# A change to a kernel

A Trainium2 kernel in Tile for eight cores. Each change is traced through the code before it is run; then its result is given, and at the end why.

## The inputs

From the reference program:

~~~python
D_MODEL = 1024
BATCH = 1
SEQ = 256
DEPTH = 2
CHUNK = 64
N_MIXERS = 2
CONV_WIDTH = 31
HGRN_EXPAND = 128
HGRN_HEADS = D_MODEL // HGRN_EXPAND
HEAD_K = HGRN_EXPAND
HEAD_V = D_MODEL // HGRN_HEADS
FFN_DIM = 2816
N_EXPERTS = 8
TOP_K = 2
EXPERT_DIM = 3584
N_EVEN = (DEPTH + 1) // 2
N_ODD = DEPTH // 2
EPS = 1e-6
kernel_name = "hybrid_conformer_hgrn2_moe_trunk"
_drawn_inputs = setup_float32
def setup_float32(seed: int = 0) -> dict:
    key = jax.random.key(0)
    ks = jax.random.split(key, 24)
    d, f32 = D_MODEL, jnp.float32
    def nrm(k, shape, fan_in, scale=1.0):
        return jax.random.normal(k, shape, f32) * (scale * fan_in ** -0.5)
    def gain(k, shape):
        return 1.0 + 0.05 * jax.random.normal(k, shape, f32)
    def bias(k, shape):
        return 0.02 * jax.random.normal(k, shape, f32)
    return {
        "x": jax.random.normal(ks[0], (BATCH, SEQ, d), f32),
        "norm_g": gain(ks[1], (DEPTH, 4, d)),
        "conv_w_in": nrm(ks[2], (N_EVEN, d, 2 * d), d),
        "conv_b_in": bias(ks[3], (N_EVEN, 2 * d)),
        "conv_dw_w": nrm(ks[4], (N_EVEN, CONV_WIDTH, d), CONV_WIDTH),
        "conv_dw_b": bias(ks[5], (N_EVEN, d)),
        "conv_ln_g": gain(ks[6], (N_EVEN, d)),
        "conv_ln_b": bias(ks[7], (N_EVEN, d)),
        "conv_w_out": nrm(ks[8], (N_EVEN, d, d), d),
        "conv_b_out": bias(ks[9], (N_EVEN, d)),
        "hgrn_w_in": nrm(ks[10], (N_ODD, d, 4 * d), d),
        "hgrn_lower_bounds": 0.5 * jax.random.normal(ks[11], (DEPTH, d), f32),
        "hgrn_norm_g": gain(ks[12], (N_ODD, HEAD_V)),
        "hgrn_w_out": nrm(ks[13], (N_ODD, d, d), d),
        "ffn_w_gu": nrm(ks[14], (N_EVEN, d, 2 * FFN_DIM), d),
        "ffn_w_down": nrm(ks[15], (N_EVEN, FFN_DIM, d), FFN_DIM),
        "moe_router": nrm(ks[16], (N_ODD, d, N_EXPERTS), d),
        "moe_w_gu": nrm(ks[17], (N_ODD, N_EXPERTS, d, 2 * EXPERT_DIM), d),
        "moe_w_down": nrm(ks[18], (N_ODD, N_EXPERTS, EXPERT_DIM, d), EXPERT_DIM),
    }
def setup_float32(seed=0):
    import zlib
    import numpy as np
    out = dict(_drawn_inputs(seed))
    spreads = {}
    factors = {}
    for name, (base, spread) in spreads.items():
        noise = np.random.default_rng([zlib.crc32(name.encode()), seed]).standard_normal(out[name].shape)
        drawn = base * np.exp(spread * noise) if base else spread * noise
        out[name] = __import__('jax').numpy.asarray(drawn.astype(out[name].dtype))
    for name, factor in factors.items():
        out[name] = (out[name] * factor).astype(out[name].dtype)
    return out
def setup_inputs():
    return {k: jnp.asarray(v).astype(jnp.bfloat16) for k, v in setup_float32(0).items()}
~~~

## The kernel

This version passes the check below. Parts that the changes do not touch are left out, as marked.

~~~python
import numpy as np
import concourse.bass as bass
from concourse import mybir
ALL = ("core_a", "core_b", "hbm")
BF = mybir.dt.bfloat16
FH = mybir.dt.float16
F32 = mybir.dt.float32
AF = mybir.ActivationFunctionType
OP = mybir.AluOpType
LNEXP = "natural_log_exp_and_others"
SILU = "silu_and_others"
GROUPS = [list(range(8))]
EPS = 1e-6
TAPS = [w for i in range(13) for w in ((i, 18 + i) if i < 13 else ())] + list(range(13, 18))
T = 256
TL = 32
C = 128
# ... lines 18 to 29 left out
def kernel(tc, ins, outs):
    nc = tc.nc
    V, S, G, PE, SP = nc.vector, nc.scalar, nc.gpsimd, nc.tensor, nc.sync
    def gate(dma, inst):
        a, b = _raw(dma), _raw(inst)
        tc.add_manual_dep(a, b.name, mybir.DependencyInfo(mybir.DependencyClass.Sync, mybir.DependencyReason.DATA), reason="pace the weight loads")
    def paced(inst, loads):
        for o, a in loads:
            gate(SP.dma_start(out=o, in_=a), inst)
    def bcast(dst, src, kind, pattern):
        with tc.collective(replica_groups=GROUPS, shared_outs=[dst], sems=1) as cc:
            (r,) = cc.sems
            inc = cc.remote_dma_broadcast_einops(dst, src, remote_sem=r, **{kind: pattern})
            cc.wait_inc(r, inc, acquire=[dst])
            return cc.last_trigger
    pid = SP.partition_id()
    with (
        tc.sbuf_pool(name="per", bufs=1) as per,
        tc.psum_pool(name="ps", bufs=7) as psp,
        tc.psum_pool(name="pj", bufs=1) as pjp,
        tc.manual_schedule(),
    ):
        def ps(shape, dt=F32):
            return psp.tile(shape, dt, name="ps", tag="ps")
        identb = per.tile([128, 128], BF, name="identb")
        identh = per.tile([128, 128], FH, name="identh")
        identf = per.tile([128, 128], F32, name="identf")
        onesm = per.tile([128, 128], BF, name="onesm")
        ones1 = per.tile([128, 128], BF, name="ones1")
        onesh = per.tile([128, 128], BF, name="onesh")
        epst = per.tile([128, 1], F32, name="epst")
        iota_c = per.tile([128, C], F32, name="iota_c")
        triu = per.tile([128, 128], BF, name="triu")
# ... lines 63 to 66 left out
        G.memset(identf[:], 0.0)
        G.affine_select(out=identf[:], in_=identf[:], pattern=[[-1, 128]], compare_op=OP.not_equal, fill=1.0, base=0, channel_multiplier=1)
        pj = pjp.tile([128, 128], F32, name="pj")
        def fill(n):
            for _ in range(n):
                PE.matmul(pj[:], onesm[:], onesm[:], start=True, stop=True)
        vec = per.tile([128, 128], F32, name="vec")
        hT = per.tile([128, 8, TL], F32, name="hT")
        eid = per.tile([128, 1], F32, name="eid")
        etab = nc.inline_tensor(np.arange(8, dtype=np.float32).reshape(8, 1), name="etab")
        def gcol(l, n):
            c = (l * 4 + n) * 8
            return vec[:, c:c + 8].unsqueeze(2).to_broadcast([128, 8, TL])
        def rstd(out, mean_sq, n):
            tmp = (per.tile([128, TL], F32, name="rtmp", tag="rtmp") if n <= TL else big_tmp)
            S.activation(out=tmp[:, 0:n], in_=mean_sq, func=AF.Ln, bias=epst[:])
            return S.activation(out=out, in_=tmp[:, 0:n], func=AF.Exp, scale=-0.5)
        def v3(c):
            return vecb[:, c:c + 8].unsqueeze(2).to_broadcast([128, 8, TL])
        def tok(t, k, j=None):
            a = t[:, k] if j is None else t[:, k, 4 * j:4 * j + 4]
            return a.rearrange("p r t -> p (r t)")
        def flat(ap):
            return ap.rearrange("p a b -> p (a b)")
        gsrc = ins["moe_w_gu"][0, 0].rearrange("(m p) f -> p m f", p=128)
        dsrc = ins["moe_w_down"][0, 0].rearrange("(m p) f -> p m f", p=128)
        def gu_halves(tiles, j):
            return [(t[:, :, h * 512:(h + 1) * 512], gsrc[:, :, h * 3584 + i * 512:h * 3584 + (i + 1) * 512])
                    for i, t in ((j, tiles[j]),) for h in range(2)]
        wgu = [per.tile([128, 8, 1024], BF, name=f"wgu{j}") for j in range(4)]
        first = [l for j in range(4) for l in gu_halves(wgu, j)]
        with tc.sbuf_pool(name="early", bufs=1) as ea:
            wfg = ea.tile([128, 8, 704], BF, name="wfg")
            wfd = ea.tile([128, 3, 1024], BF, name="wfd")
            whi = ea.tile([128, 8, 512], BF, name="whi")
            who = ea.tile([128, 1024], BF, name="who")
            sg = ea.tile([128, T], F32, name="sg")
            hid = ea.tile([128, 3, T], FH, name="hid")
            tf, Fp, Rp, kk, qq, so, rcp, og, ro, big_tmp = [ea.tile([128, T], F32, name=n) for n in ("tf", "Fp", "Rp", "kk", "qq", "so", "rcp", "og", "ro", "bt")]
            qd, kd, osq = [ea.tile([128, T], BF, name=n) for n in ("qd", "kd", "osq")]
            vv = ea.tile([128, 2, 128], FH, name="vv")
            at = ea.tile([128, 3, 128], FH, name="at")
            on = ea.tile([128, T], FH, name="on")
            qls = {L: ea.tile([128, T // (2 * L), L], FH, name=f"ql{L}") for L in (16, 32, 64, 128)}
            kls = {L: ea.tile([128, T // (2 * L), L], FH, name=f"kl{L}") for L in (16, 32, 64, 128)}
            wout = ea.tile([128, 8, 1024], BF, name="wout")
            xt = ea.tile([128, 2, 1024], BF, name="xt")
            rows = ea.tile([128, 128], BF, name="rows")
            xo = ea.tile([TL, 1024], BF, name="xo")
            win = ea.tile([128, 8, 256], BF, name="win")
            diag = ea.tile([128, 31, 128], BF, name="diag")
            rowb = ea.tile([32, 128], BF, name="rowb")
            brow = ea.tile([1, 1024], BF, name="brow")
            cmask = ea.tile([128, 128], F32, name="cmask")
            V.memset(rows[96:128, :], 0.0)
            V.memset(rowb[:], 0.0)
            for j in range(2):
                SP.dma_start(out=xt[:, j, :], in_=ins["x"][0, j * 128:(j + 1) * 128, :])
            S.dma_start(out=rows[0:64, :], in_=ins["norm_g"][:].rearrange("l n (m p) -> (l n m) p", p=128))
            S.dma_start(out=rows[64:95, :], in_=ins["conv_dw_w"][0])
            S.dma_start(out=rows[95:96, :], in_=ins["conv_dw_b"][:])
            SP.dma_start(out=rows[96:98, :], in_=ins["conv_b_in"][:].rearrange("o (h c) -> (o h) c", h=2)[:, bass.ds(pid * 128, 128)])
            S.preload_act_table_set(LNEXP)
            for h in (1, 0):
                SP.dma_start(out=win[:, :, h * 128:(h + 1) * 128],
                             in_=ins["conv_w_in"][0].rearrange("(m p) c -> p m c", p=128)[:, :, bass.ds(pid * 128 + h * 1024, 128)])
            SP.dma_start(out=rowb[0:8, :], in_=ins["conv_ln_g"][0].rearrange("(m p) -> m p", p=128))
            SP.dma_start(out=rowb[8:16, :], in_=ins["conv_ln_b"][0].rearrange("(m p) -> m p", p=128))
            SP.dma_start(out=rowb[16:18, :], in_=ins["hgrn_lower_bounds"][:])
            SP.dma_start(out=rowb[18:19, :], in_=ins["hgrn_norm_g"][:])
            SP.dma_start(out=xo[:], in_=ins["x"][0, bass.ds(pid * TL, TL), :])
            SP.dma_start(out=wout[:], in_=ins["conv_w_out"][0].rearrange("(m p) c -> p m c", p=128))
            SP.dma_start(out=brow[:], in_=ins["conv_b_out"][:])
            SP.dma_start(out=eid[:], in_=etab[bass.ds(pid, 1), :].to_broadcast([128, 1]))
            wr = per.tile([128, 8, 8], BF, name="wr")
            SP.dma_start(out=wr[:], in_=ins["moe_router"][0].rearrange("(m p) e -> p m e", p=128))
            for h in range(2):
                SP.dma_start(out=wfg[:, :, h * 352:(h + 1) * 352],
                             in_=ins["ffn_w_gu"][0].rearrange("(m p) c -> p m c", p=128)[:, :, bass.ds(pid * 352 + h * 2816, 352)])
            SP.dma_start(out=wfd[:, 0:2, :], in_=ins["ffn_w_down"][0, 0:256, :].rearrange("(m p) c -> p m c", p=128))
            SP.dma_start(out=wfd[0:96, 2, :], in_=ins["ffn_w_down"][0, 256:352, :])
            ms = ea.tile([128, 2], F32, name="ms")
# ... lines 149 to 177 stand in the diff
                e.tensor_scalar(out=diag[:, w, :], in0=identb[:], scalar1=vec[:, 64 + w:65 + w], scalar2=0.5, op0=OP.mult, op1=OP.mult)
            V.tensor_scalar(out=sm[:, 0:1], in0=vec[:, 97:98], scalar1=0.5, scalar2=None, op0=OP.mult)
            for w in range(12):
                tap(V, w)
            for w in range(18, 31):
                tap(G, w)
            pa, pg = ps([128, T]), ps([128, T])
# ... lines 185 to 196 stand in the diff
            pvb = ps([128, 32], BF)
            PE.transpose(pvb[:], rowb[:], identb[0:32, 0:32])
            V.tensor_copy(out=vecb[:], in_=pvb[:])
            V.tensor_copy(out=sm[:, 6:7], in_=vecb[:, 18:19])
            V.tensor_tensor(out=sm[:, 1:2], in0=vecb[:, 17:18], in1=vecb[:, 16:17], op=OP.subtract)
            S.activation(out=sm[:, 2:3], in_=sm[:, 1:2], func=AF.Tanh, scale=0.5)
            S.preload_act_table_set(LNEXP)
            V.tensor_scalar(out=sm[:, 3:4], in0=sm[:, 2:3], scalar1=0.25, scalar2=0.75, op0=OP.mult, op1=OP.add)
            V.tensor_scalar(out=sm[:, 4:5], in0=sm[:, 2:3], scalar1=-0.25, scalar2=0.25, op0=OP.mult, op1=OP.add)
            V.tensor_scalar(out=sm[:, 5:6], in0=sm[:, 4:5], scalar1=-1.0, scalar2=None, op0=OP.mult)
            pc = ps([128, T])
            for i, w in enumerate(TAPS):
                PE.matmul(pc[:], diag[:, w, :], upad[:, w:w + T], start=(i == 0), stop=(i == 30))
            yc = ea.tile([128, T], FH, name="yc")
            e0 = V.tensor_scalar(out=yc[:], in0=pc[:], scalar1=vec[:, 95:96], scalar2=None, op0=OP.add)
            paced(e0, [(whi[:, :, h * 128:(h + 1) * 128], ins["hgrn_w_in"][0].rearrange("(m p) c -> p m c", p=128)[:, :, bass.ds(pid * 128 + h * 1024, 128)]) for h in range(4)]
                  + [(who[:], ins["hgrn_w_out"][0])])
            ya = per.tile([128, 8, TL], FH, name="ya")
            bcast(ya[:], yc[:], "rearrange", "R p (S t) -> S p R t")
            G.iota(iota_c[:], pattern=[[1, C]], base=0, channel_multiplier=0, allow_small_or_imprecise_dtypes=True)
            G.memset(triu[:], 1.0)
            G.affine_select(out=triu[:], in_=triu[:], pattern=[[1, 128]], compare_op=OP.is_gt, fill=0.0, base=0, channel_multiplier=-1)
            G.memset(cmask[:], 1.0)
            G.affine_select(out=cmask[:], in_=cmask[:], pattern=[[1, 128]], compare_op=OP.is_ge, fill=0.0, base=0, channel_multiplier=-1)
            px = ps([128, 8, TL], BF)
# ... lines 222 to 227 stand in the diff
            y0 = ea.tile([128, 8, TL], F32, name="y0")
            V.tensor_tensor(out=y0[:], in0=ya[:], in1=pm[:].unsqueeze(1).to_broadcast([128, 8, TL]), op=OP.subtract)
            ysq = ea.tile([128, 8, TL], BF, name="ysq")
# ... lines 231 to 236 stand in the diff
            rv = ea.tile([128, TL], F32, name="rv")
            rstd(rv[:], pvv[:], TL)
            V.tensor_tensor(out=yg[:], in0=yg[:], in1=rv[:].unsqueeze(1).to_broadcast([128, 8, TL]), op=OP.mult)
            V.tensor_tensor(out=yg[:], in0=yg[:], in1=v3(8), op=OP.add)
            S.preload_act_table_set(SILU)
            z = ea.tile([128, 8, TL], FH, name="z")
# ... lines 243 to 321 stand in the diff
                for k in range(8):
# ... lines 323 to 338 stand in the diff
            def grow(L):
                f, r = seg(Fp, L), seg(Rp, L)
                ns = T // (2 * L)
                tot2 = f[:, :, 1, L - 1:L].to_broadcast([128, ns, L])
                if L == 1:
                    V.tensor_copy(out=r[:, :, 0, :], in_=tot2)
                    V.memset(r[:, :, 1, :], 1.0)
                else:
                    V.tensor_tensor(out=r[:, :, 0, :], in0=r[:, :, 0, :], in1=tot2, op=OP.mult)
                tot1 = f[:, :, 0, L - 1:L].to_broadcast([128, ns, L])
                V.tensor_tensor(out=f[:, :, 1, :], in0=f[:, :, 1, :], in1=tot1, op=OP.mult)
            for L in (1, 2, 4):
                grow(L)
            f8, r8, c8 = seg(Fp, 8), seg(Rp, 8), seg(rcp, 8)
            V.tensor_scalar(out=c8[:, :, 0, :], in0=r8[:, :, 0, :], scalar1=1e-37, scalar2=None, op0=OP.max)
            V.tensor_scalar(out=c8[:, :, 1, :], in0=f8[:, :, 1, :], scalar1=1e-37, scalar2=None, op0=OP.max)
            V.reciprocal(out=rcp[:], in_=rcp[:])
            V.tensor_tensor(out=seg(kd, 8)[:, :, 0, :], in0=seg(kk, 8)[:, :, 0, :], in1=r8[:, :, 0, :], op=OP.mult)
            V.tensor_tensor(out=seg(kd, 8)[:, :, 1, :], in0=seg(kk, 8)[:, :, 1, :], in1=c8[:, :, 1, :], op=OP.mult)
            V.tensor_tensor(out=seg(qd, 8)[:, :, 0, :], in0=seg(qq, 8)[:, :, 0, :], in1=c8[:, :, 0, :], op=OP.mult)
            V.tensor_tensor(out=seg(qd, 8)[:, :, 1, :], in0=seg(qq, 8)[:, :, 1, :], in1=f8[:, :, 1, :], op=OP.mult)
            pA = ps([128, 3, 128])
            for j in range(2):
                PE.matmul(pA[:, j, :], kd[:, j * 128:(j + 1) * 128], qd[:, j * 128:(j + 1) * 128], start=True, stop=True)
            grow(8)
            for L in (16, 32, 64, 128):
                ql = qls[L]
                kl = kls[L]
                V.tensor_tensor(out=kl[:], in0=seg(kk, L)[:, :, 0, :], in1=seg(Rp, L)[:, :, 0, :], op=OP.mult)
                V.tensor_tensor(out=ql[:], in0=seg(qq, L)[:, :, 1, :], in1=seg(Fp, L)[:, :, 1, :], op=OP.mult)
                for s in range(T // (2 * L)):
                    s0 = 2 * L * s
                    j, o = s0 // 128, s0 % 128
                    if L == 128:
                        dst = pA[:, 2, :]
                    else:
                        dst = pA[o:o + L, j, o + L:o + 2 * L]
                    PE.matmul(dst, kl[:, s, :], ql[:, s, :], start=True, stop=True)
                if L < 128:
                    grow(L)
            V.memset(at[:, 0:2, :], 0.0)
            for j in range(2):
                V.copy_predicated(out=at[:, j, :], mask=cmask[:].bitcast(mybir.dt.uint32), data=pA[:, j, :])
            S.copy(out=at[:, 2, :], in_=pA[:, 2, :])
            pO = ps([128, T])
            PE.matmul(pO[:, 0:128], vv[:, 0, :], at[:, 0, :], start=True, stop=True)
            PE.matmul(pO[:, 128:256], vv[:, 0, :], at[:, 2, :], start=True, stop=False)
            PE.matmul(pO[:, 128:256], vv[:, 1, :], at[:, 1, :], start=False, stop=True)
            S.activation(out=osq[:], in_=pO[:], func=AF.Square)
            V.scalar_tensor_tensor(out=og[:], in0=pO[:], scalar=sm[:, 6:7], in1=so[:], op0=OP.mult, op1=OP.mult)
            pR = ps([128, T])
# ... lines 390 to 404 stand in the diff
                    PE.matmul(pl[:, j, :], tok(u3, k, j), wr[:, k, :], start=(k == 0), stop=(k == 7))
            lg = per.tile([128, 2, 8], F32, name="lg")
            V.tensor_copy(out=lg[:], in_=pl[:])
            mx = per.tile([128, 2, 8], F32, name="mx")
            mi = per.tile([128, 2, 8], mybir.dt.uint32, name="mi")
            for j in range(2):
                V.max(out=mx[:, j, :], in_=lg[:, j, :])
                V.max_index(out=mi[:, j, :], in_max=mx[:, j, :], in_values=lg[:, j, :])
            df = per.tile([128, 2], F32, name="df")
# ... lines 414 to 420 stand in the diff
            V.tensor_scalar(out=pw[:, :, 1], in0=pw[:, :, 0], scalar1=-0.5, scalar2=0.5, op0=OP.mult, op1=OP.add)
# ... lines 422 to 429 stand in the diff
            PE.matmul(pp[:, 1:2], triu[:], mkb[:, 1:2], start=False, stop=True)
            pos = per.tile([128, 2], F32, name="pos")
            V.tensor_copy(out=pos[:], in_=pp[:])
            Pm = per.tile([128, 2, C], FH, name="Pm")
# ... lines 434 to 444 stand in the diff
                for m in range(8):
                    PE.transpose(tp[:, m, :], tok(u3, m, j), identh[:])
                if j:
# ... lines 448 to 454 stand in the diff
                    m = q * 4 + mm
                    for j in range(2):
                        PE.matmul(p[:, mm, :], ut[:, j, m * 128:(m + 1) * 128], Pm[:, j, :], start=(j == 0), stop=(j == 1))
                if q:
                    V.tensor_copy(out=xe[:, 4 * q:4 * q + 4, :], in_=p[:])
                else:
                    S.copy(out=xe[:, 4 * q:4 * q + 4, :], in_=p[:])
            pt = ps([128, T], FH)
            for j in range(2):
                PE.transpose(pt[:, j * 128:(j + 1) * 128], Pg[:, j, :], identh[:])
            gsel = per.tile([128, T], FH, name="gsel")
            V.tensor_copy(out=gsel[:], in_=pt[:])
            he = per.tile([128, 28, C], BF, name="he")
            pY = [ps([128, 512]) for _ in range(2)]
            def down(j):
                for h in range(2):
                    PE.matmul(pY[h][:], he[:, j, :], wd[j // 4][:, j % 4, h * 512:(h + 1) * 512], start=(j == 0), stop=(j == 27))
            for j2 in range(14):
                p = ps([128, 4, C])
                for h in range(2):
                    for i in range(2):
                        j = 2 * j2 + i
                        for k in range(8):
                            PE.matmul(p[:, h * 2 + i, :], wgu[j // 4][:, k, h * 512 + (j % 4) * 128:h * 512 + (j % 4) * 128 + 128], xe[:, k, :], start=(k == 0), stop=(k == 7))
                sg = per.tile([128, 2, C], F32, name="sge", tag="sge", bufs=2)
                S.activation(out=sg[:], in_=p[:, 0:2, :], func=AF.Silu)
                V.tensor_tensor(out=he[:, 2 * j2:2 * j2 + 2, :], in0=sg[:], in1=p[:, 2:4, :], op=OP.mult)
# ... lines 482 to 493 stand in the diff
                PE.transpose(pf2[:, b, :], hf2[:, b].rearrange("p t g -> p (t g)"), identf[:])
            fo = per.tile([128, 256], BF, name="fo")
            V.tensor_copy(out=fo[:], in_=pf2[:].rearrange("p b c -> p (b c)"))
            fin = per.tile([128, 8, 256], BF, name="fin", tag="rsd")
            bcast(fin[:], fo[:], "repeat", "R p f -> S p R f")
            SP.dma_start(out=outs[0][0].flatten().rearrange("(r p f) -> p r f", r=8, p=128), in_=fin[:])
~~~

## The check

Each version is built for the chip and then run in the instruction-level simulator with its race detector on. The run must end, and the outputs must be finite and agree with the reference within bounds. A version can fail by a data race, a semaphore race, a deadlock, NaN or inf, wrong values, a read of memory that it has not written, or a refusal by the build. The simulator fills memory that was never written with NaN and refuses most reads of bytes that still belong to an earlier tile. Tile gives a tile its slot at its first write; tiles of one tag take their slots in the order in which the code first writes them, while other ready work may be reordered; a deadlock over slots is found when the kernel is built. The race detector takes semaphore waits and drains, with what follows from them, as order. Queue order serves between TensorE's matmuls and transposes, except in the row-tile case below; on another engine it does not order a compute instruction's write after an earlier compute instruction's read, whatever the distance. It also counts as data races, when nothing orders them, two engines on one PSUM bank and 32-partition quadrant, reads included; two matmuls from different row tiles of one tiling mode into one bank and quadrant; and two Pool instructions in which different Q7 cores both read or both write the same 16 partitions, the cores being counted from each operand's start partition. A wait on an engine's compute instruction covers its earlier compute instructions. Most reads of SBUF or PSUM bytes last written under another tensor's name are refused, padding included.

## Change 1, to the kernel above

~~~diff
--- before.py
+++ after.py
@@ -149,29 +149,29 @@
             rs = ea.tile([128, 2], F32, name="rs")
             junk = ea.tile([128, 1024], BF, name="junk")
             junk2 = ea.tile([128, 1024], BF, name="junk2")
-            xn = ea.tile([128, 2, 1024], FH, name="xn")
-            fill(30)
-            S.activation(out=junk[:], in_=xt[:, 0, :], func=AF.Square, scale=1.0 / 32.0, accum_out=ms[:, 0:1])
             V.tensor_copy(out=identb[:], in_=identf[:])
             V.tensor_copy(out=identh[:], in_=identf[:])
-            V.scalar_tensor_tensor(out=junk2[:], in0=xt[:, 1, :], scalar=1.0 / 1024.0, in1=xt[:, 1, :], op0=OP.mult, op1=OP.mult, accum_out=ms[:, 1:2])
-            for j in range(2):
-                rstd(rs[:, j:j + 1], ms[:, j:j + 1], 1)
-                V.tensor_scalar(out=xn[:, j, :], in0=xt[:, j, :], scalar1=rs[:, j:j + 1], scalar2=None, op0=OP.mult)
-            S.preload_act_table_set(SILU)
+            fill(22)
+            tps = [ps([128, 4, T], BF) for _ in range(2)]
+            for j in range(2):
+                for m in range(8):
+                    PE.transpose(tps[m % 2][:, m // 2, j * 128:(j + 1) * 128], xt[:, j, m * 128:(m + 1) * 128], identb[:])
             pv = ps([128, 128], BF)
             PE.transpose(pv[:], rows[:], identb[:])
+            S.activation(out=junk[:], in_=xt[:, 0, :], func=AF.Square, scale=1.0 / 32.0, accum_out=ms[:, 0:1])
+            V.scalar_tensor_tensor(out=junk2[:], in0=xt[:, 1, :], scalar=1.0 / 1024.0, in1=xt[:, 1, :], op0=OP.mult, op1=OP.mult, accum_out=ms[:, 1:2])
             V.tensor_copy(out=vec[:], in_=pv[:])
             xnT = ea.tile([128, 8, T], FH, name="xnT")
-            tps = [ps([128, 4, T], FH) for _ in range(2)]
-            for j in range(2):
-                for m in range(8):
-                    PE.transpose(tps[m // 4][:, m % 4, j * 128:(j + 1) * 128], xn[:, j, m * 128:(m + 1) * 128], identh[:])
-            for m in range(8):
-                if m % 2:
-                    S.activation(out=xnT[:, m, :], in_=tps[m // 4][:, m % 4, :], func=AF.Copy, scale=vec[:, m:m + 1])
-                else:
-                    V.tensor_scalar(out=xnT[:, m, :], in0=tps[m // 4][:, m % 4, :], scalar1=vec[:, m:m + 1], scalar2=None, op0=OP.mult)
+            for m in range(0, 8, 2):
+                V.tensor_scalar(out=xnT[:, m, :], in0=tps[0][:, m // 2, :], scalar1=vec[:, m:m + 1], scalar2=None, op0=OP.mult)
+            for m in range(1, 8, 2):
+                S.activation(out=xnT[:, m, :], in_=tps[1][:, m // 2, :], func=AF.Copy, scale=vec[:, m:m + 1])
+            rstd(rs[:], ms[:], 2)
+            S.preload_act_table_set(SILU)
+            rl = ea.tile([128, 2, 128], F32, name="rl")
+            rall0 = ea.tile([128, T], F32, name="rall0")
+            for j in range(2):
+                V.tensor_copy(out=rl[:, j, :], in_=rs[:, j:j + 1].to_broadcast([128, 128]))
             sm = per.tile([128, 8], F32, name="sm")
             vecb = ea.tile([128, 32], F32, name="vecb")
             def tap(e, w):
@@ -185,12 +185,20 @@
             for h, p in ((1, pg), (0, pa)):
                 for k in range(8):
                     PE.matmul(p[:], win[:, k, h * 128:(h + 1) * 128], xnT[:, k, :], start=(k == 0), stop=(k == 7))
+                if h:
+                    prb = ps([128, T])
+                    for j in range(2):
+                        PE.matmul(prb[:, j * 128:(j + 1) * 128], rl[:, j, :], identf[:], start=True, stop=True)
+                    S.copy(out=rall0[:], in_=prb[:])
+            fill(12)
             th = ea.tile([128, T], F32, name="th")
             av = ea.tile([128, T], F32, name="av")
             upad = ea.tile([128, 30 + T], FH, name="upad")
             V.memset(upad[:, 0:30], 0.0)
-            S.activation(out=th[:], in_=pg[:], func=AF.Tanh, scale=0.5, bias=sm[:, 0:1])
-            V.tensor_scalar(out=av[:], in0=pa[:], scalar1=vec[:, 96:97], scalar2=None, op0=OP.add)
+            V.tensor_tensor(out=th[:], in0=pg[:], in1=rall0[:], op=OP.mult)
+            S.activation(out=th[:], in_=th[:], func=AF.Tanh, scale=0.5, bias=sm[:, 0:1])
+            V.tensor_tensor(out=av[:], in0=pa[:], in1=rall0[:], op=OP.mult)
+            S.activation(out=av[:], in_=av[:], func=AF.Identity, bias=vec[:, 96:97])
             V.scalar_tensor_tensor(out=upad[:, 30:], in0=th[:], scalar=1.0, in1=av[:], op0=OP.add, op1=OP.mult)
             for w in range(12, 18):
                 tap(V, w)
@@ -222,6 +230,7 @@
             for m in range(8):
                 PE.transpose(px[:, m, :], xo[:, m * 128:(m + 1) * 128], identb[0:TL, 0:TL])
             V.tensor_copy(out=hT[:], in_=px[:])
+            fill(14)
             pm = ps([128, TL])
             for m in range(8):
                 PE.matmul(pm[:], onesm[:], ya[:, m, :], start=(m == 0), stop=(m == 7))
@@ -231,6 +240,7 @@
             S.activation(out=ysq[:], in_=y0[:], func=AF.Square)
             yg = ea.tile([128, 8, TL], F32, name="yg")
             V.tensor_tensor(out=yg[:], in0=y0[:], in1=v3(0), op=OP.mult)
+            fill(14)
             pvv = ps([128, TL])
             for m in range(8):
                 PE.matmul(pvv[:], onesm[:], ysq[:, m, :], start=(m == 0), stop=(m == 7))
@@ -243,79 +253,100 @@
             S.activation(out=z[:], in_=yg[:], func=AF.Silu)
             S.preload_act_table_set(LNEXP)
             po = ps([128, 8, TL])
+            fill(30)
             for mo in range(8):
                 PE.matmul(po[:, mo, :], brow[:, mo * 128:(mo + 1) * 128], ones1[0:1, 0:TL], start=True, stop=False)
                 for k in range(8):
                     PE.matmul(po[:, mo, :], wout[:, k, mo * 128:(mo + 1) * 128], z[:, k, :], start=False, stop=(k == 7))
-            def msq(src, dst_rs):
+            def msq(src, dst_rs, warm=8):
                 sq = per.tile([128, 8, TL], BF, name="sq", tag="sq")
                 S.activation(out=sq[:], in_=src, func=AF.Square)
                 p = ps([128, TL])
+                fill(warm)
                 for m in range(8):
                     PE.matmul(p[:], onesm[:], sq[:, m, :], start=(m == 0), stop=(m == 7))
                 return rstd(dst_rs[:], p[:], TL)
             def b3(r):
                 return r[:].unsqueeze(1).to_broadcast([128, 8, TL])
-            def residual(u, l, n, out=None):
+            def residual(u, l, n, out):
                 r = per.tile([128, TL], F32, name="rr", tag="rr")
                 ug = per.tile([128, 8, TL], F32, name="ug", tag="ug")
                 msq(u, r)
                 V.tensor_tensor(out=ug[:], in0=u, in1=gcol(l, n), op=OP.mult)
                 V.tensor_tensor(out=ug[:], in0=ug[:], in1=b3(r), op=OP.mult)
-                if out is not None:
-                    gb = lambda a: a.rearrange("p (g b) t -> p g b t", b=2)
-                    return V.tensor_tensor(out=out, in0=gb(hT[:]), in1=gb(ug[:]), op=OP.add)
-                return V.tensor_tensor(out=hT[:], in0=hT[:], in1=ug[:], op=OP.add)
-            def norm_gather(l, n):
+                gb = lambda a: a.rearrange("p (g b) t -> p g b t", b=2)
+                return V.tensor_tensor(out=out, in0=gb(hT[:]), in1=gb(ug[:]), op=OP.add)
+            def residual_gather(u, l, n, l2, n2, loads):
                 r = per.tile([128, TL], F32, name="rr", tag="rr")
-                hg = per.tile([128, 8, TL], F32, name="ug", tag="ug")
+                ug = per.tile([128, 8, TL], F32, name="ug", tag="ug")
+                u2 = per.tile([128, 8, TL], F32, name="u2", tag="u2")
+                hg = per.tile([128, 8, TL], F32, name="hg", tag="hg")
                 hn = per.tile([128, 8, TL], FH, name="hn", tag="hn")
-                msq(hT[:], r)
-                V.tensor_tensor(out=hg[:], in0=hT[:], in1=gcol(l, n), op=OP.mult)
-                last = V.tensor_tensor(out=hn[:], in0=hg[:], in1=b3(r), op=OP.mult)
+                V.tensor_tensor(out=hg[:], in0=hT[:], in1=gcol(l2, n2), op=OP.mult)
+                msq(u, r)
+                V.tensor_tensor(out=ug[:], in0=u, in1=gcol(l, n), op=OP.mult)
+                V.tensor_tensor(out=u2[:], in0=ug[:], in1=gcol(l2, n2), op=OP.mult)
+                V.tensor_tensor(out=u2[:], in0=u2[:], in1=b3(r), op=OP.mult)
+                sent = V.tensor_tensor(out=hn[:], in0=hg[:], in1=u2[:], op=OP.add)
+                dst = per.tile([128, 8, 8, TL], FH, name="ag", tag="ag")
+                bcast(dst[:], hn[:], "repeat", "R p m t -> S p m R t")
+                V.tensor_tensor(out=ug[:], in0=ug[:], in1=b3(r), op=OP.mult)
+                V.tensor_tensor(out=hT[:], in0=hT[:], in1=ug[:], op=OP.add)
+                r2 = per.tile([128, TL], F32, name="r2", tag="r2")
+                msq(hT[:], r2, 20)
                 S.preload_act_table_set(SILU)
-                dst = per.tile([128, 8, 8, TL], FH, name="ag", tag="ag")
-                t = bcast(dst[:], hn[:], "repeat", "R p m t -> S p m R t")
-                return dst, last
-            def reduce_scatter(part):
-                dst = per.tile([128, 8, 8, TL], FH, name="rsd", tag="rsd")
-                t = bcast(dst[:], part[:], "rearrange", "R p m (S t) -> S p R m t")
+                rall = per.tile([128, 8, TL], F32, name="rall", tag="rall")
+                bcast(rall[:], r2[:], "repeat", "R p t -> S p R t")
+                paced(sent, loads)
+                return dst, rall[:].rearrange("p r t -> p (r t)")
+            def columns(rall):
+                p = ps([128, 2])
+                for j in range(2):
+                    PE.matmul(p[:, j:j + 1], rall[0:1, j * 128:(j + 1) * 128], identf[0:1, 0:1], start=True, stop=True)
+                c = per.tile([128, 2], F32, name="rcol", tag="rcol")
+                V.tensor_copy(out=c[:], in_=p[:])
+                return c
+            def reduce_scatter(nk, lhs, rhs, loads):
+                part = per.tile([128, 8, T], FH, name="part", tag="part")
+                dst = per.tile([128, 2, 8, 4, TL], FH, name="rsd", tag="rsd")
+                for h in range(2):
+                    for q in range(2 * h, 2 * h + 2):
+                        p = ps([128, 2, T])
+                        for mm in range(2):
+                            m = q * 2 + mm
+                            for k in range(nk):
+                                PE.matmul(p[:, mm, :], lhs(k, m), rhs(k), start=(k == 0), stop=(k == nk - 1))
+                        if q % 2:
+                            last = V.tensor_copy(out=part[:, 2 * q:2 * q + 2, :], in_=p[:])
+                        else:
+                            S.copy(out=part[:, 2 * q:2 * q + 2, :], in_=p[:])
+                    bcast(dst[:, h], part[:, 4 * h:4 * h + 4, :], "rearrange", "R p m (S t) -> S p R m t")
+                paced(last, loads)
+                fill(24)
                 p = ps([128, 8, TL])
-                for r in range(8):
-                    PE.matmul(flat(p[:]), identh[:], dst[:, r].rearrange("p m t -> p (m t)"), start=(r == 0), stop=(r == 7))
-                return p, t
-            def partial_out(nk, lhs, rhs):
-                part = per.tile([128, 8, T], FH, name="part", tag="part")
-                for q in range(4):
-                    p = ps([128, 2, T])
-                    for mm in range(2):
-                        m = q * 2 + mm
-                        for k in range(nk):
-                            PE.matmul(p[:, mm, :], lhs(k, m), rhs(k), start=(k == 0), stop=(k == nk - 1))
-                    if q % 2:
-                        last = V.tensor_copy(out=part[:, 2 * q:2 * q + 2, :], in_=p[:])
-                    else:
-                        S.copy(out=part[:, 2 * q:2 * q + 2, :], in_=p[:])
-                return part, last
-            residual(po[:], 0, 1)
-            u1, e1 = norm_gather(0, 2)
-            paced(e1, first[0:3])
+                for h in range(2):
+                    for r in range(8):
+                        PE.matmul(flat(p[:, 4 * h:4 * h + 4, :]), identh[:], dst[:, h, r].rearrange("p m t -> p (m t)"), start=(r == 0), stop=(r == 7))
+                return p
+            u1, rall = residual_gather(po[:], 0, 1, 0, 2, first[0:3])
+            fill(16)
             FT = (128, 128, 96)
+            up = [ea.tile([128, T], F32, name=f"up{i}") for i in range(2)]
             for j in range(3):
                 n = FT[j]
                 pg, pu = ps([128, T]), ps([128, T])
                 for p, off in ((pg, 0), (pu, 352)):
                     for k in range(8):
                         PE.matmul(p[0:n, :], wfg[:, k, off + j * 128:off + j * 128 + n], tok(u1, k), start=(k == 0), stop=(k == 7))
-                S.activation(out=sg[0:n, :], in_=pg[0:n, :], func=AF.Silu)
-                V.tensor_tensor(out=hid[0:n, j, :], in0=sg[0:n, :], in1=pu[0:n, :], op=OP.mult)
+                V.tensor_tensor(out=sg[0:n, :], in0=pg[0:n, :], in1=rall[0:n, :], op=OP.mult)
+                S.activation(out=sg[0:n, :], in_=sg[0:n, :], func=AF.Silu)
+                V.tensor_tensor(out=up[j % 2][0:n, :], in0=pu[0:n, :], in1=rall[0:n, :], op=OP.mult)
+                V.tensor_tensor(out=hid[0:n, j, :], in0=sg[0:n, :], in1=up[j % 2][0:n, :], op=OP.mult)
             S.preload_act_table_set(LNEXP)
-            part, e2 = partial_out(3, lambda k, m: wfd[0:FT[k], k, m * 128:(m + 1) * 128], lambda k: hid[0:FT[k], k, :])
-            u, t2 = reduce_scatter(part)
-            paced(e2, first[3:4])
-            residual(u[:], 0, 3)
-            u2, e3 = norm_gather(1, 0)
-            paced(e3, first[4:7])
+            fill(8)
+            u = reduce_scatter(3, lambda k, m: wfd[0:FT[k], k, m * 128:(m + 1) * 128], lambda k: hid[0:FT[k], k, :], first[3:4])
+            u2, rall = residual_gather(u[:], 0, 3, 1, 0, first[4:7])
+            fill(16)
             pf, pq, pog = ps([128, T]), ps([128, T]), ps([128, T])
             pvt = ps([128, 2, 128])
             def proj(p, h):
@@ -323,16 +354,21 @@
                     PE.matmul(p[:], whi[:, k, h * 128:(h + 1) * 128], tok(u2, k), start=(k == 0), stop=(k == 7))
             proj(pf, 1)
             proj(pq, 0)
+            rcol = columns(rall)
             for j in range(2):
                 for k in range(8):
                     PE.matmul(pvt[:, j, :], tok(u2, k, j), whi[:, k, 256:384], start=(k == 0), stop=(k == 7))
             proj(pog, 3)
-            S.activation(out=tf[:], in_=pf[:], func=AF.Tanh, scale=0.5)
+            V.tensor_tensor(out=tf[:], in0=pf[:], in1=rall, op=OP.mult)
+            S.activation(out=tf[:], in_=tf[:], func=AF.Tanh, scale=0.5)
+            V.tensor_tensor(out=qq[:], in0=pq[:], in1=rall, op=OP.mult)
             V.tensor_scalar(out=Fp[:], in0=tf[:], scalar1=sm[:, 4:5], scalar2=sm[:, 3:4], op0=OP.mult, op1=OP.add)
             V.tensor_scalar(out=kk[:], in0=tf[:], scalar1=sm[:, 5:6], scalar2=sm[:, 4:5], op0=OP.mult, op1=OP.add)
-            S.activation(out=qq[:], in_=pq[:], func=AF.Silu)
-            S.copy(out=vv[:], in_=pvt[:])
-            S.activation(out=so[:], in_=pog[:], func=AF.Silu)
+            S.activation(out=qq[:], in_=qq[:], func=AF.Silu)
+            for j in range(2):
+                S.activation(out=vv[:, j, :], in_=pvt[:, j, :], func=AF.Copy, scale=rcol[:, j:j + 1])
+            V.tensor_tensor(out=so[:], in0=pog[:], in1=rall, op=OP.mult)
+            S.activation(out=so[:], in_=so[:], func=AF.Silu)
             S.preload_act_table_set(LNEXP)
             def seg(t, L):
                 return t[:].rearrange("p (s h l) -> p s h l", h=2, l=L)
@@ -390,15 +426,12 @@
             PE.matmul(pR[:], onesh[:], osq[:], start=True, stop=True)
             rstd(ro[:], pR[:], T)
             V.tensor_tensor(out=on[:], in0=og[:], in1=ro[:], op=OP.mult)
-            part, e4 = partial_out(1, lambda k, m: who[:, m * 128:(m + 1) * 128], lambda k: on[:])
-            u, t4 = reduce_scatter(part)
-            paced(e4, first[7:8])
+            u = reduce_scatter(1, lambda k, m: who[:, m * 128:(m + 1) * 128], lambda k: on[:], first[7:8])
         with tc.sbuf_pool(name="late", bufs=1, reuse_waits="tile") as la:
             wd = [la.tile([128, 4, 1024], BF, name=f"wd{j}") for j in range(7)]
             wgu += [la.tile([128, 8, 1024], BF, name=f"wgu{j}") for j in (6, 5, 4)][::-1]
-            residual(u[:], 1, 1)
-            u3, e5 = norm_gather(1, 2)
-            paced(e5, [l for j in (4, 5, 6) for l in gu_halves(wgu, j)] + [(wd[j][:], dsrc[:, 4 * j:4 * j + 4, :]) for j in range(7)])
+            u3, rall = residual_gather(u[:], 1, 1, 1, 2, [l for j in (4, 5, 6) for l in gu_halves(wgu, j)] + [(wd[j][:], dsrc[:, 4 * j:4 * j + 4, :]) for j in range(7)])
+            fill(16)
             pl = ps([128, 2, 8])
             for j in range(2):
                 for k in range(8):
@@ -414,7 +447,9 @@
             pw = per.tile([128, 2, 2], F32, name="pw")
             eq = per.tile([128, 2, 2], F32, name="eq")
             mif = per.tile([128, 2, 2], F32, name="mif")
+            rcol = columns(rall)
             V.tensor_tensor(out=df[:], in0=mx[:, :, 0], in1=mx[:, :, 1], op=OP.subtract)
+            V.tensor_tensor(out=df[:], in0=df[:], in1=rcol[:], op=OP.mult)
             V.tensor_copy(out=mif[:], in_=mi[:, :, 0:2])
             V.tensor_scalar(out=eq[:], in0=mif[:], scalar1=eid[:], scalar2=None, op0=OP.is_equal)
             S.activation(out=pw[:, :, 0], in_=df[:], func=AF.Tanh, scale=0.5)
@@ -422,8 +457,10 @@
             V.tensor_scalar(out=pw[:, :, 0], in0=pw[:, :, 0], scalar1=0.5, scalar2=0.5, op0=OP.mult, op1=OP.add)
             mk = per.tile([128, 2], F32, name="mk")
             mkb = per.tile([128, 2], BF, name="mkb")
+            mkr = per.tile([128, 2], F32, name="mkr")
             V.tensor_tensor(out=mk[:], in0=eq[:, :, 0], in1=eq[:, :, 1], op=OP.add)
             V.tensor_copy(out=mkb[:], in_=mk[:])
+            V.tensor_tensor(out=mkr[:], in0=mk[:], in1=rcol[:], op=OP.mult)
             pp = ps([128, 2])
             PE.matmul(pp[:, 0:1], triu[:], mkb[:, 0:1], start=True, stop=True)
             PE.matmul(pp[:, 1:2], ones1[:], mkb[:, 0:1], start=True, stop=False)
@@ -434,11 +471,11 @@
             Pg = per.tile([128, 2, C], FH, name="Pg")
             gt = per.tile([128, 2], F32, name="gt")
             for j in range(2):
-                V.tensor_scalar(out=Pm[:, j, :], in0=iota_c[:], scalar1=pos[:, j:j + 1], scalar2=mk[:, j:j + 1], op0=OP.is_equal, op1=OP.mult)
+                V.tensor_scalar(out=Pm[:, j, :], in0=iota_c[:], scalar1=pos[:, j:j + 1], scalar2=mkr[:, j:j + 1], op0=OP.is_equal, op1=OP.mult)
             V.tensor_tensor(out=eq[:], in0=eq[:], in1=pw[:], op=OP.mult)
             V.tensor_tensor(out=gt[:], in0=eq[:, :, 0], in1=eq[:, :, 1], op=OP.add)
             for j in range(2):
-                V.tensor_scalar(out=Pg[:, j, :], in0=Pm[:, j, :], scalar1=gt[:, j:j + 1], scalar2=None, op0=OP.mult)
+                V.tensor_scalar(out=Pg[:, j, :], in0=iota_c[:], scalar1=pos[:, j:j + 1], scalar2=gt[:, j:j + 1], op0=OP.is_equal, op1=OP.mult)
             ut = per.tile([128, 2, 1024], FH, name="ut")
             for j in range(2):
                 tp = ps([128, 8, 128], FH)
@@ -448,7 +485,7 @@
                     V.tensor_copy(out=ut[:, j, :], in_=flat(tp[:]))
                 else:
                     S.copy(out=ut[:, j, :], in_=flat(tp[:]))
-            xe = per.tile([128, 8, C], FH, name="xe")
+            xe = per.tile([128, 8, C], FH, name="xe", tag="xe")
             for q in range(2):
                 p = ps([128, 4, C])
                 for mm in range(4):
@@ -482,12 +519,11 @@
             S.preload_act_table_set(LNEXP)
             for j in range(28):
                 down(j)
-            ye = per.tile([128, 1024], BF, name="ye")
+            ye = per.tile([128, 1024], BF, name="ye", tag="xe")
             S.copy(out=ye[:, 0:512], in_=pY[0][:])
             V.tensor_copy(out=ye[:, 512:], in_=pY[1][:])
-            part, _ = partial_out(1, lambda k, m: ye[:, m * 128:(m + 1) * 128], lambda k: gsel[:])
-            u, t6 = reduce_scatter(part)
-            hf2 = per.tile([128, 2, TL, 4], F32, name="hf2")
+            u = reduce_scatter(1, lambda k, m: ye[:, m * 128:(m + 1) * 128], lambda k: gsel[:], [])
+            hf2 = per.tile([128, 2, TL, 4], F32, name="hf2", tag="hg")
             residual(u[:], 1, 3, hf2[:].rearrange("p b t g -> p g b t"))
             pf2 = ps([128, 2, 128])
             for b in range(2):
~~~

### Trace

1. Hunks in order.
 - 149–177: `xn` goes. Raw `xt` is transposed (BF) into two `tps` tiles; `rstd(rs[:], ms[:], 2)` handles both columns; `rl`, `rall0` are new in `early`; the split becomes m even/odd.
 - 185: `prb`, `rl`×`identf` matmul, copy to `rall0`; `th`, `av` multiplied by it; fills.
 - 222, 231: `fill(14)` twice.
 - 243: `residual_gather`, `columns`, a two-half `reduce_scatter`; tags `ug`, `u2`, `hg`, `hn`, `ag`, `r2`, `rall`, `rsd`; `up` tiles; FFN scaled by `rall`.
 - 323: HGRN projections scaled by `rall`, `rcol`.
 - 390: the third gather moves into `late`.
 - 414–434: `rcol`, `mkr`, `Pg`.
 - 448, 482: `xe`/`ye` share tag `xe`; `hf2` takes tag `hg`.

2. First hunk, operands. `PE.transpose(tps[m % 2][:, m // 2, ...], xt[...], identb[:])`: BF output, BF input, BF identity. `[128, 4, 256]` BF is 2048 bytes, one bank. For m=0: tile 0 slot 0; m=5: tile 1 slot 2; m=7: tile 1 slot 3. Readers use `tps[0][:, m // 2, :]` for even m and `tps[1]` for odd m, so Vector reads one bank and Scalar the other. Under the old `m // 4` mapping both engines read each bank. The indices agree.

3. Does `rstd(rs[:], ms[:], 2)` fit its helper? n=2 ≤ TL, so `rtmp` is `[128, 32]` and `tmp[:, 0:2]` is used. `ms[:, 0:1]` is written by the Square on Scalar, `ms[:, 1:2]` by Vector's accumulator output; both columns exist before Ln. `preload(LNEXP)` came earlier. Copy and Square are table fillers, so Copy with a pointer scale between is harmless, and `preload(SILU)` follows rstd. The old Copy already ran there. It closes.

4. Mathematics of hunk one. `xnT = x^T * g`, without rstd per token. The projections give p[c, t]; th = tanh(0.5·(p·r[t]) + 0.5·b), matching `sm[:, 0:1]` = 0.5·b. `av` = p·r + bias by Identity, a filler function. `rall0` is `rl[:, j, :]` as lhsT: out[m, n] = Σ_k rl[k, j, m]·identf[k, n] = rs[n, j]. That is a row broadcast, with both operands F32. Output `prb` is `[128, 256]` F32, 1024 bytes in its own slot. Tokens j·128+n match column j. It closes. FP16 range of x·g is a few units.

5. PSUM tag `ps`, 7 slots, early part. First writes run `tps`×2, `pv`, then `pg` (h=1), `prb`, then `pa`. The tile calls are `pa, pg = ps(..), ps(..)`, but slots go at first write. The tiles total six before `pvb`; `tps` and `pv` are released after their readers. Seventh: `pvb`; eighth: `pc`, which reuses the slot of `pv`, long read. No cycle. `pj` has its own pool and only `fill` writes it; nothing reads it. `fill(22)` reads `onesm`, whose memset lies in omitted lines, and the same fill existed before.

6. In-place steps. `S.activation(out=th[:], in_=th[:])` follows Vector's write of `th`; tracked dependencies order that. The later `scalar_tensor_tensor` reads `th`, `av` from Scalar. Fine.

7. `residual_gather`, first call: u = `po[:]`, PSUM. `hg = hT·g2`. `msq(u, r)` takes Square from PSUM. `ug = u·g1` has one PSUM input; `u2 = ug·g2·r`; `hn = hg + u2` equals (hT + u·g1·r)·g2, FP16. After that `ug = ug·r` while `u2` has already read `ug`; `hT += ug`. Then `r2` is rstd of the new hT. Is the write of `ug` after the reading `u2` op on the same engine ordered? The race detector does not take queue order for a write after an earlier read on Vector, but Tile's WAR tracking emits it, and the chain `u2` → `u2` → `hn` is waited anyway. Closes.

8. Tags in that call. `rr`, `r2`, `sq`, `rtmp`: `sq` is used twice per call and `rtmp` twice, with sequential release. Is `r` (tag `rr`) still needed when another `rr` is written? Reads of `r` end at `ug·b3(r)`, and the next `rr` belongs to the next residual. Order of first writes: `r` at rstd; `r2` has its own tag. Good.

9. Broadcasts. `dst` `[128, 8, 8, TL]` with pattern `"R p m t -> S p m R t"`: the passing code has that same pattern; reader `tok(t, k)` takes `t[:, k]` as (r t). For `rall`: `"R p t -> S p R t"` into `[128, 8, TL]` F32 gives 32 values from each of 8 ranks, token order r·32+t. `r2` is identical on all partitions, since `onesm` sums over partitions into all of them. 4-byte data is moved by plain DMA copy; no cast. `rall[:].rearrange("p r t -> p (r t)")` is an AP `[128, 256]`, and uses `rall[0:n, :]` and `rall` itself are APs. Good.

10. Can a sender overwrite a remote `ag`, `rall` or `rsd` buffer before its reader finished? The collective declares `shared_outs=[dst]`, whose cross-core release is the builder's concern. Data dependency supports it too: a core sends `ag` #2 only after receiving every peer's `rsd` partial, which each peer makes after its reads of `ag` #1 and `rall` #1. For `rall` #2 likewise. For the halves of `rsd`: half h of round 2 is sent after receipt of `ag` #2 from every peer, which needs the peer's summed `rsd` #1 in `hn`. Both halves are read before `msq(u)`. For `hn`, the local source is overwritten in round 2 only after its DMA has read it, and Tile tracks that. `fin` takes tag `rsd` as in unchanged code: `fin` `[128, 8, 256]` BF is 4096 bytes, `rsd` is 2·8·4·32·2 = 4096 bytes. Sent after summing the final `rsd` on this core, yet a peer may not have read its own `rsd`.

11. Step 10's last point: does anything order a peer's PE read of `rsd` against this core's `fin` write? No data exchange lies between. The same hazard stood before with `fin` tagged `rsd` and a single-part `dst`, and the changed code does not shorten it: the order is taken from the collective's `shared_outs` handling, the peer having to own the slot. That handling is not in the printed code, and it is the same construct for each broadcast. For the two halves, `dst[:, h]` is a partial view: `shared_outs=[dst]` names half 0, then half 1, of one tile. Half 1's bytes are distinct (2048 bytes at offset 2048), so each release and acquire covers its own view.

12. Half patterns: `part[:, 4h:4h+4, :]` is (p, m=4, 256) with `"R p m (S t) -> S p R m t"`, giving dst p, R, 4, 32, equal to `dst[:, h]` `[128, 8, 4, TL]`. Loop h=0: q=0,1, m=0..3; `part[:, 0:4]`. h=1: q=2,3, `part[:, 4:8]`. `p` `[128, 2, 256]` F32 is one 2048-byte bank. The sum: `flat(p[:, 4h:4h+4, :])` is 128 F32 columns; rhs `dst[:, h, r]` is 128 contiguous columns. In one bank the second group's start clears bits, but group 0 has finished, and start on h=1 clears only bits. Data remains. Right.

13. `columns(rall)`: lhsT `rall[0:1, 0:128]` F32, K=1; rhs `identf[0:1, 0:1]` = 1.0. Out `[128, 1]` for j=0 and 1: each is r of token j·128+p. Both operands begin at partition 0. `rall` at HGRN is an AP of a `per` tile. `rcol` is reallocated in `late` through the same tag; the first was read by the vv copies.

14. FFN: `up[j % 2]` j=0,1,2 → 0,1,0; `up[0]` at j=2 is rewritten after its read by `hid` j=0, tracked. `sg` in place. For n=96, partitions 0–95 on all operands. `pg·rall` reads one PSUM and one SBUF input. Good.

15. HGRN and `ps` slots. Slots alive at `columns`: `pf`, `pq`, `pvt`, `pog`, plus `p`. First writes: `pf`, `pq`, `columns` p, `pvt`, `pog`; five, while `u` is done. Under 7. `rall` arrives later than `ag`; `columns` on PE waits for `rall`, which needs `msq(hT)` matmuls and `fill(20)` issued earlier on PE. No cycle. `qq` scaled then Silu; `tf` scaled then Tanh; `vv[:, j]` scaled per token by `rcol[:, j]` with tokens on partitions. Right.

16. Late section. `residual_gather(u[:], ...)` is called inside the `late` pool, and `u` is PSUM. `loads` are gated on `sent`. Wait: gated `paced(sent, loads)` stands in the code after both broadcasts, but its loads are issued on SP and gated only on `sent`. `rall` is in `per`. `late` reuses `early` bytes with `reuse_waits="tile"`; last `early` readers (`on`, `who`) are tracked.

17. Routing. `u3` is unscaled by r. Top-2 order is invariant under r > 0; `df·rcol` restores the logit gap before Tanh. `Pm` carries mask·r, so `xe` = Σ u3·r·one-hot. `Pg` = (iota==pos)·gt; gt = eq·pw is zero for unselected tokens. `columns` appears before `df`; its PSUM tile adds one beside `pl`. `mkr` reads `mk` and `rcol`. Fine.

18. Tag `xe`: FH and BF `[128, 8, C]`=2048 bytes, `ye` `[128, 1024]` BF = 2048. `ye` is first written after `down(27)`; `xe` reads ended with the j2=13 matmuls. `pY` ×2 plus `p` tiles fit. Tag `hg`: `hg` 8·32·4 = 1024 bytes; `hf2` 2·32·4·4 = 1024; `residual` does not use `hg`, so no cycle. The view `"p b t g -> p g b t"` gives (4, 2, 32), as `gb` does.

19. Space. `per` gains `u2`, `hg` (replacing `hf2`), `rall` 1 KiB each, small columns, and drops one `xe`/`ye` (2 KiB). `early` loses `xn` (4096 bytes) and gains `rl` 1024, `rall0` 1024, `up` 2048: equal. Growth in `per` is about nil: +1024 `u2`, +1024 `rall`, +128 `r2`, `rcol`, `mkr` of small size, less 2048, with `hg`/`hf2` shared. With padding of small tiles, a few hundred bytes. The total is not formed here.

20. Precision: `u3`, `hn` unnormalised in FP16; hT of order one to a few. `ag` at l=0 before rstd has no overflow risk. Matmul of F32 `rl` with `identf` is legal: both F32. `tok(u3,k,j)` FP16 with `wr` BF was in the passing code, both 2-byte.

21. Forecast: no certain fault was found. The riskiest new access is the split `rsd` exchange and the extra `rall` broadcast; step 10 closes the data order between rounds by the round trips, and each wait precedes its readers. The residual risk is the builder's handling of partial `shared_outs` and a tight space total. A pass is the likeliest result.

Verdict before the run: it passes the check (chance of passing: 73 in 100).

### Result

The version passed the check.

## Why change 1 passed

A near version read memory that it had not written, or went out of bounds:

~~~text
concourse.bass_interp.WorkerFailure: Worker process crashed during simulation: 1 (exit code 1), 2 (exit code 1), 3 (exit code 1), 4 (exit code 1), 5 (exit code 1), 6 (exit code 1), 7 (exit code 1), 8 (exit code 1)
Worker 1 raised RuntimeError: Attempt to read data for sbuf tensor identb_107 (id: 6) accessed memory that's uninitialized
(The other workers' errors are in this exception's `raised`, and on stderr.)
~~~

From that version to this one:

~~~diff
--- before.py
+++ after.py
@@ -150,4 +150,6 @@
             junk = ea.tile([128, 1024], BF, name="junk")
             junk2 = ea.tile([128, 1024], BF, name="junk2")
+            V.tensor_copy(out=identb[:], in_=identf[:])
+            V.tensor_copy(out=identh[:], in_=identf[:])
             fill(22)
             tps = [ps([128, 4, T], BF) for _ in range(2)]
@@ -157,6 +159,4 @@
             pv = ps([128, 128], BF)
             PE.transpose(pv[:], rows[:], identb[:])
-            V.tensor_copy(out=identb[:], in_=identf[:])
-            V.tensor_copy(out=identh[:], in_=identf[:])
             S.activation(out=junk[:], in_=xt[:, 0, :], func=AF.Square, scale=1.0 / 32.0, accum_out=ms[:, 0:1])
             V.scalar_tensor_tensor(out=junk2[:], in0=xt[:, 1, :], scalar=1.0 / 1024.0, in1=xt[:, 1, :], op0=OP.mult, op1=OP.mult, accum_out=ms[:, 1:2])
~~~

The change moves the transposes ahead of the norm: `PE.transpose(tps[m % 2][:, m // 2, j * 128:(j + 1) * 128], xt[:, j, m * 128:(m + 1) * 128], identb[:])` now needs only the raw `xt` and the identity. That makes `identb` the place most easily broken, because its only printed writer is `V.tensor_copy(out=identb[:], in_=identf[:])`.

Tile orders a read after a write that the code has already traced; it cannot make a read wait for a write that comes later in the code. In the passing version the copies stand before `fill(22)` and the transposes, so each transpose waits for Vector's write.

In the near version the two copies stood below `PE.transpose(pv[:], rows[:], identb[:])`. The transposes came first and read bytes nobody had written. The message names it: "Attempt to read data for sbuf tensor identb_107 (id: 6) accessed memory that's uninitialized". It does not name the instruction; the first transpose of `xt` is the likely reader. The copy of `identh` moved along, but none of the moved transposes reads it. `identf` is written earlier by `G.memset` and `G.affine_select`.

The deciding rule rests on the code's order, the check's refusal of unwritten memory, and the message.

On a chip. No chip run of this version is shown, and a pass in the simulator leaves that open.

The trace in hindsight. The forecast was right, but step 2, which took up the deciding transposes, checked dtypes and banks and never asked who writes `identb` first; the riskiest access named in step 21 was the `rsd` exchange instead.

Step 5: "The tiles total six before `pvb`" holds: two `tps`, `pv`, `pg`, `prb` and `pa` make six, so its "Seventh: `pvb`; eighth: `pc`" stands.

Step 2: "Under the old `m // 4` mapping both engines read each bank" is true of the old code.

Step 8: "`sq` is used twice per call" holds.

Step 1: "the third gather moves into `late`" is false: the old `u3, e5 = norm_gather(1, 2)` already stood inside the `late` pool.

Step 3: "The old Copy already ran there" is false: the old Copies stood after `S.preload_act_table_set(SILU)`, while the new ones stand before it, under `LNEXP`.

Steps 10 and 11 left the release of `rsd` before `fin` to the unprinted handling of `shared_outs`; the pass settles that for the simulator only. Step 19 formed no total; the build accepted the space.

To carry over. When a change moves matmuls or transposes earlier, check for each operand, the identity included, that its write already stands above the new place in the code.
